# Hybrid sparse attention, memory attention and retention block with gated output projection

A Trainium2 kernel in Tile, and a series of changes to it. Each change is traced through the code, then its result is given.

The kernel normalises x, transposes it into high and low float32r columns, and projects it through weight pieces that the sync queue loads and that are split into two parts before use. Python generators trace the work: `g_stream` issues the projections, while `a_stream` issues the softmax units and then `ret_stream`, with `need` and `done` ordering one against the other. Matmuls and transposes fill PSUM banks of the tags `bS`, `bT`, `bU` and `bG`, which ACT and DVE evacuate, and POOL scales the softmax rows. Each branch result is multiplied by a gate tile `zo[k]`, split again by `og_tile`, and projected by `out_job`. `finish` divides each row by its root mean square, adds the residual and stores it. Slots and semaphores follow from the tracked accesses to each tile.

## The inputs

The reference program's inputs, by name, type and shape:

~~~text
x: float32 [1, 512, 1024]
mem: float32 [1, 256, 1024]
pre_norm_g: float32 [1, 1024]
post_norm_g: float32 [1, 1024]
mem_norm_g: float32 [1, 1024]
w_in: float32 [1, 1024, 6424]
w_mem_kv: float32 [1, 1024, 1024]
nsa_pe_k: float32 [1, 32, 64]
nsa_w1_k: float32 [1, 2048, 128]
nsa_w2_k: float32 [1, 128, 64]
nsa_pe_v: float32 [1, 32, 64]
nsa_w1_v: float32 [1, 2048, 128]
nsa_w2_v: float32 [1, 128, 64]
ret_gn_g: float32 [1, 512]
w_out: float32 [1, 2048, 1024]
~~~

## The kernel

This version passes the check below. Parts that the changes do not touch are left out, as marked.

~~~python
import math
from contextlib import ExitStack
import numpy as np
import concourse.bass as bass
import concourse.tile as tile
from concourse import mybir
F32 = mybir.dt.float32
F32R = mybir.dt.float32r
AF = mybir.ActivationFunctionType
ALU = mybir.AluOpType
AX = mybir.AxisListType
PSUM = bass.MemoryType.PSUM
S = 512
D = 1024
NEG = -3.0e38
EPS = 1e-6
COLS = {}
_o = 0
for _n, _w in (("mq", 512), ("mk", 512), ("mv", 512), ("nq", 512), ("nkc", 128), ("nvc", 128), ("nks", 128),
               ("nvs", 128), ("nkw", 128), ("nvw", 128), ("gate", 24), ("rq", 256), ("rk", 256), ("rv", 512),
               ("cq", 512), ("z", 2048)):
    COLS[_n] = (_o, _w)
    _o += _w
def _win(name, a=0, b=None):
    o, w = COLS[name]
    return ("w_in", o + a, o + (w if b is None else b))
JOBS = [
# ... lines 28 to 51 left out
OUT_ORDER = [4, 5, 6, 7, 0, 1, 2, 3, 12, 13, 14, 15, 8, 9, 10, 11]
def _width(spec):
    return sum(b - a for _, a, b in spec)
# ... lines 55 to 66 left out
PIECES, W_TOTAL = _pieces()
def pack_weights(w_in, w_mem, w1_k, w1_v, w_out):
    src = {"w_in": w_in.reshape(8, 128, -1), "w_mem": w_mem.reshape(8, 128, -1)}
    out = np.empty(W_TOTAL, np.float32)
    for name, spec in JOBS:
# ... lines 72 to 74 left out
        elif isinstance(spec, str):
            full = (w1_k if spec == "w1_k" else w1_v).reshape(16, 128, 128)
        else:
            full = np.concatenate([src[s][:, :, a:b] for s, a, b in spec], axis=2)
        full = full.transpose(1, 0, 2)
# ... lines 80 to 104 left out
            tabs.append(t.reshape(128, 512))
    return consts, np.concatenate(tabs, axis=1).astype(np.float32)
def small_params(mem_g, gn_g, pe_k, pe_v, w2_k, w2_v):
    pes = []
    for pe in (pe_k, pe_v):
        t = pe.reshape(16, 2, 64).transpose(2, 1, 0).reshape(64, 32)
        pes.append(np.concatenate([t, t], axis=0))
    return np.concatenate([mem_g.reshape(8, 128).T, gn_g.reshape(4, 128).T, pes[0], pes[1], w2_k, w2_k, w2_v],
                          axis=1).astype(np.float32)
TILE = dict(schedule_with_timeline_sim=True, auto_bufs=True)
RAWB, WB, PB = 3, 4, 5
SLOTS = 14
PS_BUFS = {"S": 2, "T": 2, "U": 2, "G": 2}
BANKS = {"S": "S", "T": "T", "U": "U", "G": "G", "C": "U"}
OUT_BANKS = ("GGUU", "SSTT")
DT, DV = 3, 2
LATER = 5000
RATIO = (1.9, 2.0, 2.0, 1.3)
def hybrid_kernel(ctx, tc, io):
    nc = tc.nc
    PE, ACT, DVE, POOL = nc.tensor, nc.scalar, nc.vector, nc.gpsimd
    sb = ctx.enter_context(tc.tile_pool(name="sb", bufs=1))
    psum = ctx.enter_context(tc.tile_pool(name="ps", bufs=1, space=PSUM))
    def bank(tag):
        tag = BANKS[tag]
        return psum.tile([128, 512], F32, name="b" + tag, tag="b" + tag, bufs=PS_BUFS[tag])
    def t_(shape, dt, tag, bufs=1):
        return sb.tile(shape, dt, name=tag, tag=tag, bufs=bufs)
    def mm(out, a, b, first, last):
        PE.matmul(out, a, b, start=first, stop=last)
    def cost(n):
        return max(107, 0.4235 * n)
    free = list(range(SLOTS))
    def grab(n):
        while len(free) < n:
            yield ("wait", lambda: len(free) >= n)
        return [free.pop(0) for _ in range(n)]
    def slot(i, shape, dt):
        return sb.tile(shape, dt, name=f"R{i}", tag=f"R{i}", bufs=1)
    done = set()
    pending = []
    acc = {"g": 0.0, "a": 0.0, "r": 1.0, "G": 0.0, "hold": 0.0}
    def later(name):
        pending.append((acc["G"] + LATER, name))
    def need(*names):
        for n in names:
            if n not in done:
                yield ("wait", lambda n=n: n in done)
    consts = t_([128, 512], F32, "consts")
    small = t_([128, 268], F32, "small")
# ... lines 155 to 162 left out
    def plan(*names):
        for i in range(len(PIECES[names[0]])):
            for name in names:
                pindex[name, i] = len(plist)
                plist.append((name, i))
    raw, wt = {}, {}
    state = {"load": 0, "split": 0}
    def load_to(i):
        while state["load"] <= min(i, len(plist) - 1):
            j = state["load"]
            name, k = plist[j]
            off, n = PIECES[name][k]
            raw[j] = t_([128, 1120], F32, "wraw", RAWB)
            nc.sync.dma_start(raw[j][:, :n], io["w"][off:off + 128 * n].rearrange("(p f) -> p f", p=128))
            state["load"] += 1
# ... lines 178 to 190 left out
    def piece(name, k, ahead=2):
        i = pindex[(name, k)]
        load_to(i + ahead + RAWB)
        split_to(i + ahead)
        return wt[i]
    def split_rows(H, L, ps, scale=None):
        if scale is None:
            ACT.copy(H, ps)
            DVE.tensor_tensor(L, ps, H.bitcast(F32), op=ALU.subtract)
        else:
            ACT.activation(H, ps, AF.Copy, scale=scale)
            DVE.scalar_tensor_tensor(L, ps, scale, H.bitcast(F32), op0=ALU.mult, op1=ALU.subtract)
    hH = t_([128, 8, 512], F32R, "hH")
    hL = t_([128, 8, 512], F32R, "hL")
    def row_rstd(xt, junk, st):
        ACT.activation(junk, xt, AF.Square, accum_out=st[:, 0:1])
        ACT.activation(st[:, 1:2], st[:, 0:1], AF.Sqrt, bias=eps, scale=1.0 / D)
        DVE.reciprocal(st[:, 0:1], st[:, 1:2])
    def x_columns(t, xt):
        for c in range(2):
            pT = bank("T")
            for k in range(4):
                kt = 4 * c + k
                PE.transpose(pT[:, 128 * k:128 * k + 128], xt[:, 128 * kt:128 * kt + 128], ident)
            src = pT.rearrange("p (k q) -> p k q", k=4)
            d = (slice(None), slice(4 * c, 4 * c + 4), slice(128 * t, 128 * t + 128))
            split_rows(hH[d], hL[d], src)
    mst = [t_([128, 2], F32, f"mst{t}") for t in range(2)]
    memT = []
    def mem_load(ids):
        xs = []
        for t in range(2):
            xt = slot(ids[t], [128, 1024], F32)
            nc.sync.dma_start(xt, io["mem"][128 * t:128 * t + 128, :])
            xs.append(xt)
        return xs
    def mem_rstd(xs):
        for t in range(2):
            row_rstd(xs[t], xs[t], mst[t])
            yield 0
    mem_x = []
    def mem_scale(ids):
        mem_ids["tmp"] = ids
        mem_x.extend(mem_load(ids))
        for _ in range(4):
            yield 0
        for t in range(2):
            DVE.tensor_scalar(mem_x[t], mem_x[t], mst[t][:, 0:1], None, op0=ALU.mult)
            yield 0
    def mem_columns():
        ids = yield from grab(4)
        mem_ids["x"] = ids
        for k2 in range(4):
            mt = slot(ids[k2], [128, 2, 2, 256], F32R)
            for k in range(2):
                kt = 2 * k2 + k
                pT = bank("T")
                for t in range(2):
                    PE.transpose(pT[:, 128 * t:128 * t + 128], mem_x[t][:, 128 * kt:128 * kt + 128], ident)
                H, L = mt[:, 0, k, :], mt[:, 1, k, :]
                memT.append((H, L))
                ACT.activation(H, pT[:, 0:256], AF.Copy, scale=mem_g[:, kt:kt + 1])
                DVE.scalar_tensor_tensor(L, pT[:, 0:256], mem_g[:, kt:kt + 1], H.bitcast(F32),
                                         op0=ALU.mult, op1=ALU.subtract)
                yield 218
        free.extend(mem_ids["tmp"])
    zo = {}
    def z_evac(k0):
        def evac(m, ps):
            zo[k0 + m] = t_([128, 512], F32, f"zo{k0 + m}")
            ACT.activation(zo[k0 + m], ps, AF.Tanh, scale=0.5)
            DVE.scalar_tensor_tensor(zo[k0 + m], zo[k0 + m], 1.0, ps, op0=ALU.add, op1=ALU.mult)
        return evac
    qtiles, ktiles, vtiles = {}, {}, {}
    def q_pair(keys, ps, scale, sid):
        t = slot(sid, [128, 2, 512], F32R)
        for a in range(2):
            r, o = slice(64 * a, 64 * a + 64), slice(64 - 64 * a, 128 - 64 * a)
            q = t[:, a, :]
            ACT.activation(q[r], ps[r], AF.Copy, scale=scale)
            DVE.scalar_tensor_tensor(q[o], ps[r], scale, q[r].bitcast(F32), op0=ALU.mult, op1=ALU.subtract)
            qtiles[keys[a]] = q
    def k_pair(keys, ps, sids):
        ks = [slot(i, [128, 2, 512], F32R) for i in sids]
        rows = [slice(0, 64), slice(64, 128)]
        for a in range(2):
            ACT.copy(ks[a][rows[a], 0, :], ps[rows[a]])
            DVE.tensor_tensor(ks[a][rows[a], 1, :], ps[rows[a]], ks[a][rows[a], 0, :].bitcast(F32), op=ALU.subtract)
        for a in range(2):
            DVE.tensor_copy(ks[a][rows[1 - a]], ks[a][rows[a]].bitcast(F32))
            ktiles[keys[a]] = ks[a]
    def h_cols(kt):
        return hH[:, kt, :], hL[:, kt, :]
    def m_cols(kt):
        return memT[kt]
    def dim_job(name, cols, N, evac):
        ps = [bank("G") for _ in range(2)]
        for pi in range(2):
            w = piece(name, pi)
            for m in range(2):
                for k in range(4):
                    kt = 4 * pi + k
                    H, L = cols(kt)
                    c = slice(256 * k + 128 * m, 256 * k + 128 * m + 128)
                    mm(ps[m][:, :N], w[:, 0, c], H, kt == 0, False)
                    mm(ps[m][:, :N], w[:, 0, c], L, False, False)
                    mm(ps[m][:, :N], w[:, 1, c], H, False, kt == 7)
                    yield 3 * cost(N)
                if pi == 1:
                    evac(m, ps[m])
                    yield 0
        later(name)
    def tok_tile(name, cols, t, n, evac, ahead=2, then=None):
        ps = bank("G")
        tk = slice(128 * t, 128 * t + 128)
        for pi in range(2):
            w = piece(name, pi, max(ahead - pi, 0))
            for k in range(4):
                kt = 4 * pi + k
                H, L = cols(kt)
# ... lines 311 to 319 left out
    def tok_job(name, cols, ntok, n, evac):
        for t in range(ntok):
            yield from tok_tile(name, cols, t, n, evac)
        later(name)
    def v_evac(sids):
        vs = [slot(i, [128, 2, 4, 128], F32R) for i in sids]
        def evac(t, ps):
            for a in range(2):
                src = ps[:, 128 * a:128 * a + 128].rearrange("p (h d) -> p h d", h=2)
                split_rows(vs[a][:, :, t, 0:64], vs[a][:, :, t, 64:128], src)
        return vs, evac
    gates = t_([128, 4, 24], F32, "gates")
    def nv_evac(sids):
        vs, base = v_evac(sids)
        def evac(t, ps):
            base(t, ps)
            DVE.tensor_copy(gates[:, t, :], ps[:, 256:280])
            if t == 3:
                gt = gates.rearrange("p t c -> p (t c)")
                ACT.activation(gt, gt, AF.Exp, scale=-1.0)
                DVE.tensor_scalar(gt, gt, 2.0, 2.0, op0=ALU.mult, op1=ALU.add)
                DVE.reciprocal(gt, gt)
        return vs, evac
    mk, mv, cq = {}, {}, {}
    def mk_evac(h0, sid):
        tile_ = slot(sid, [128, 2, 2, 256], F32R)
        def evac(m, ps):
            mk[h0 + m] = tile_[:, m]
            split_rows(tile_[:, m, 0, :], tile_[:, m, 1, :], ps[:, 0:256])
        return evac
    def mv_evac(c0, tiles):
        def evac(t, ps):
            mv[t] = tiles[t]
            c = slice(c0, c0 + 256)
            split_rows(tiles[t][:, 0, c], tiles[t][:, 1, c], ps[:, 0:256])
        return evac
    def cq_evac(h0, sids):
        def evac(m, ps):
            q = slot(sids[m], [128, 2, 512], F32R)
            cq[h0 + m] = q
            split_rows(q[:, 0, :], q[:, 1, :], ps, 128.0 ** -0.5)
        return evac
    cmp_f, cmp_hid = {}, {}
    def nkvc_evac(sids):
        def evac(m, ps):
            f = slot(sids[m], [128, 16, 64], F32)
            f4 = f.rearrange("p k (g n) -> p k g n", g=2)
            DVE.memset(f4[:, :, :, 31:32], 0.0)
            tmp = t_([128, 512], F32, "P", PB)
            ACT.copy(tmp, ps)
            pv = tmp.rearrange("p (n c) -> p c n", c=16)
            pe = pe_cols[m].rearrange("p (r k) -> p r k", r=2)
            for g in range(2):
                gs = slice(64 * g, 64 * g + 64)
                for r in range(2):
                    for hf in range(2):
                        ks = slice(8 * hf, 8 * hf + 8)
                        DVE.tensor_tensor(f4[64 * r:64 * r + 64, ks, g, 0:31], pv[gs, r::2, hf:hf + 31],
                                          pe[gs, r, ks][:, :, None].to_broadcast([64, 8, 31]), op=ALU.add)
            cmp_f[m] = (f, sids[m])
        return evac
    def cmp_split(m):
        f, sid = cmp_f[m]
        ids = yield from grab(2)
        fs = [slot(i, [128, 8, 2, 64], F32R) for i in ids]
        for c in range(2):
            fc = f[:, 8 * c:8 * c + 8, :]
            ACT.copy(fs[c][:, :, 0, :], fc)
            DVE.tensor_tensor(fs[c][:, :, 1, :], fc, fs[c][:, :, 0, :].bitcast(F32), op=ALU.subtract)
        free.append(sid)
        cmp_f[m] = (fs, ids)
    def with_cmp(job, name, m):
        ps = None
        fs, ids = cmp_f[m]
        for c in range(2):
            for _ in range(8):
                yield next(job)
            w = piece(name, c)
            if ps is None:
                ps = bank("C")
            for k in range(8):
                mm(ps[:, 0:256], fs[c][:, k, :, :], w[:, :, 128 * k:128 * k + 128], c + k == 0, c + k == 8)
                yield 109
        yield from job
        tmp = t_([64, 256], F32, "P", PB)
        ACT.copy(tmp, ps[64:128, 0:256])
        DVE.tensor_tensor(tmp, ps[0:64, 0:256], tmp, op=ALU.add)
        cmp_hid[m] = t_([64, 128], F32, f"chid{m}")
        DVE.tensor_tensor(cmp_hid[m], tmp[:, 0:128], tmp[:, 128:256], op=ALU.add)
        free.extend(ids)
    def ride(job, rider, start=2, every=3):
        for n, y in enumerate(job):
            yield y
            if n >= start and (n - start) % every == 0:
                r = next(rider, None)
                while isinstance(r, tuple):
                    yield r
                    r = next(rider, None)
                if r:
                    yield r
        yield from rider
    cz, vcz, cids = [], [], []
    def cmp_second():
        ids = yield from grab(2)
        cids.extend(ids)
        for m in range(2):
            ACT.activation(cmp_hid[m], cmp_hid[m], AF.Silu)
        w2 = t_([128, 2, 192], F32R, "P", PB)
        ACT.copy(w2[:, 0, :], w2raw)
        DVE.tensor_tensor(w2[:, 1, :], w2raw, w2[:, 0, :].bitcast(F32), op=ALU.subtract)
        z = slot(ids[0], [128, 2, 2, 224], F32R)
        POOL.memset(z.bitcast(F32), 0.0)
        vz = slot(ids[1], [128, 8, 128], F32R)
        POOL.memset(vz.bitcast(F32), 0.0)
        cz.append(z)
        vcz.append(vz)
        yield 0
        yield 0
        b = bank("C")
        PE.transpose(b[:, 0:64], cmp_hid[0], ident[0:64, 0:64])
        PE.transpose(b[:, 64:128], cmp_hid[1], ident[0:64, 0:64])
        hk = t_([128, 2, 64], F32R, "chk")
        split_rows(hk[:, 0, :], hk[:, 1, :], b[:, 0:64])
        hv = t_([128, 2, 2, 4, 32], F32R, "P", PB)
        for g in range(2):
            src = b[:, 64 + 32 * g:96 + 32 * g][:, None, :].to_broadcast([128, 4, 32])
            split_rows(hv[:, 0, g, :, :], hv[:, 1, g, :, :], src)
        yield 100
        yield 0
        b = bank("C")
        mm(b[:, 0:64], w2[:, 0, 0:128], hk[:, 0, :], True, False)
        mm(b[:, 0:64], w2[:, 0, 0:128], hk[:, 1, :], False, False)
        mm(b[:, 0:64], w2[:, 1, 0:128], hk[:, 0, :], False, True)
        for g in range(2):
            c = slice(64 + 64 * g, 128 + 64 * g)
            mm(b[:, c], hv[:, 0, g, :, :], w2[:, 0, 128:192], True, False)
            mm(b[:, c], hv[:, 0, g, :, :], w2[:, 1, 128:192], False, False)
            mm(b[:, c], hv[:, 1, g, :, :], w2[:, 0, 128:192], False, True)
        src = b[:, 0:64].rearrange("p (g n) -> p g n", g=2)
        split_rows(z[:, :, 0, 96:128], z[:, :, 1, 96:128], src)
# ... lines 460 to 462 left out
            src = b[r, 64:192].rearrange("p (g d) -> p g d", g=2)
            split_rows(vz[r, j::4, 0:64], vz[r, j::4, 64:128], src)
        yield 0
        done.add("CMP")
    ptc = {}
    def cmp_scores(g):
        ids = yield from grab(1)
        ptc[g] = (slot(ids[0], [128, 2, 512], F32R), ids[0])
        z = cz[0]
        sp = bank("C")
        n = 0
        for j in range(4):
            for hl in range(2):
                mm(sp, z[:, g, hl, 96 - 32 * j:224 - 32 * j], qtiles["n", 4 * g + j], n == 0, n == 7)
                n += 1
        sT = t_([128, 512], F32, "P", PB)
        ACT.copy(sT, sp)
        yield 8 * 216
        pT = bank("C")
        for i in range(4):
            PE.transpose(pT[:, 128 * i:128 * i + 128], sT[:, 128 * i:128 * i + 128], ident)
        sc = t_([128, 4, 4, 32], F32, "P", PB)
        for i in range(4):
            DVE.tensor_tensor(sc[:, i], pT[:, 128 * i:128 * i + 128].rearrange("p (j n) -> p j n", j=4),
                              cmpm[:, i:i + 1, :].to_broadcast([128, 4, 32]), op=ALU.add)
        st = t_([128, 2, 16], F32, "cst", 2)
        s16 = sc.rearrange("p i j n -> p (i j) n")
        DVE.tensor_reduce(st[:, 0, :], s16, axis=AX.X, op=ALU.max)
        DVE.tensor_scalar(st[:, 0, :], st[:, 0, :], -1.0e38, None, op0=ALU.max)
        DVE.tensor_tensor(s16, s16, st[:, 0, :][:, :, None].to_broadcast([128, 16, 32]), op=ALU.subtract)
        ACT.activation(s16, s16, AF.Exp)
        DVE.tensor_reduce(st[:, 1, :], s16, axis=AX.X, op=ALU.add)
        DVE.tensor_scalar(st[:, 1, :], st[:, 1, :], 1.0e-30, None, op0=ALU.max)
        DVE.reciprocal(st[:, 1, :], st[:, 1, :])
        gt = gates.rearrange("p i (h b) -> p i h b", b=3)[:, :, 4 * g:4 * g + 4, 0]
        DVE.tensor_tensor(st[:, 1, :].rearrange("p (i j) -> p i j", i=4),
                          st[:, 1, :].rearrange("p (i j) -> p i j", i=4), gt, op=ALU.mult)
        DVE.tensor_tensor(s16, s16, st[:, 1, :][:, :, None].to_broadcast([128, 16, 32]), op=ALU.mult)
        for _ in range(3):
            yield 100
        pT = bank("C")
        for i in range(4):
            PE.transpose(pT[:, 128 * i:128 * i + 128], sc[:, i].rearrange("p j n -> p (j n)"), ident)
        split_rows(ptc[g][0][:, 0, :], ptc[g][0][:, 1, :], pT)
        if g == 1:
            free.append(cids[0])
        done.add(f"PTC{g}")
        yield 436
    rrot, rtab = {}, {}
    def rq_evac(which, sids):
# ... lines 513 to 516 left out
        def evac(t, ps):
            cos = rtab[which][:, 0, t, :].rearrange("p (h c) -> p h c", h=4)
            sin = rtab[which][:, 1, t, :].rearrange("p (h c) -> p h c", h=4)
            src = ps[:, 0:256].rearrange("p (h s c) -> p h s c", h=4, s=2)
            a = rrot[which][:, t]
            b = t_([128, 4, 2, 32], F32, "P", PB)
            DVE.tensor_tensor(a[:, :, 0, :], src[:, :, 0, :], cos, op=ALU.mult)
            DVE.tensor_tensor(a[:, :, 1, :], src[:, :, 0, :], sin, op=ALU.mult)
            DVE.tensor_tensor(b[:, :, 0, :], src[:, :, 1, :], sin, op=ALU.mult)
            DVE.tensor_tensor(b[:, :, 1, :], src[:, :, 1, :], cos, op=ALU.mult)
            DVE.tensor_tensor(a[:, :, 0, :], a[:, :, 0, :], b[:, :, 0, :], op=ALU.subtract)
            DVE.tensor_tensor(a[:, :, 1, :], a[:, :, 1, :], b[:, :, 1, :], op=ALU.add)
        return evac
    def r_transpose(which, sids):
        for pr in range(2):
            pT = bank("T")
            for t in range(4):
                PE.transpose(pT[:, 128 * t:128 * t + 128],
                             rrot[which][:, t, 2 * pr:2 * pr + 2].rearrange("p h s c -> p (h s c)"), ident)
            keys = [("r", 2 * pr), ("r", 2 * pr + 1)]
            if which == 0:
                q_pair(keys, pT, 1.0, sids[pr])
            else:
                k_pair(keys, pT, sids[2 * pr:2 * pr + 2])
            yield 436
    rv = {}
    def rv_evac(c, sids):
        for a in range(2):
            rv[2 * c + a] = slot(sids[a], [128, 4, 2, 128], F32R)
        def evac(t, ps):
            for a in range(2):
                v = rv[2 * c + a]
                split_rows(v[:, t, 0, :], v[:, t, 1, :], ps[:, 128 * a:128 * a + 128])
        return evac
# ... lines 551 to 553 left out
    def og_tile(k):
        pos = OUT_ORDER.index(k)
        if pos < 8:
            if not oH:
                oH.extend(t_([128, 8, 512], F32R, n) for n in ("hH", "hL"))
            H, L = oH[0][:, pos, :], oH[1][:, pos, :]
        else:
            ids = yield from grab(1)
            o = slot(ids[0], [128, 2, 512], F32R)
            H, L = o[:, 0, :], o[:, 1, :]
        ACT.copy(H, zo[k])
        POOL.tensor_tensor(L, zo[k], H.bitcast(F32), op=ALU.subtract)
        og[k] = (H, L)
    def y_evac(c, t, src):
        cs = slice(512 * c, 512 * c + 512)
        junk = t_([128, 512], F32, "P", PB)
        ACT.activation(junk, src, AF.Square, accum_out=ssy[:, t, c:c + 1])
        DVE.tensor_tensor(ys[t][:, cs], src, pg[0][:, cs], op=ALU.mult)
    def finish(t):
        st = t_([128, 2], F32, "fst", 4)
        DVE.tensor_reduce(st[:, 0:1], ssy[:, t, :], axis=AX.X, op=ALU.add)
        ACT.activation(st[:, 1:2], st[:, 0:1], AF.Sqrt, bias=eps, scale=1.0 / D)
        DVE.reciprocal(st[:, 0:1], st[:, 1:2])
        for hf in range(2):
            cs = slice(512 * hf, 512 * hf + 512)
            DVE.scalar_tensor_tensor(ys[t][:, cs], ys[t][:, cs], st[:, 0:1], xres[t][:, cs],
                                     op0=ALU.mult, op1=ALU.add)
            nc.sync.dma_start(io["out"][128 * t:128 * t + 128, cs], ys[t][:, cs])
    def out_prepare():
# ... lines 583 to 586 left out
        for t in range(4):
            xr = t_([128, 1024], F32, "PTH" if t % 2 == 0 else "PTL", 2)
            nc.sync.dma_start(xr, io["x"][128 * t:128 * t + 128, :])
            xres.append(xr)
            ys.append(slot(ids[1 + t], [128, 1024], F32))
    def out_piece(c, ps, t, pi):
        w = piece(f"OUT{c}", pi)
        tk = slice(128 * t, 128 * t + 128)
        for k in range(2):
            kt = 2 * pi + k
            H, L = og[OUT_ORDER[kt]]
            cs = slice(512 * k, 512 * k + 512)
            mm(ps[t], H[:, tk], w[:, 0, cs], kt == 0, False)
            mm(ps[t], H[:, tk], w[:, 1, cs], False, False)
            mm(ps[t], L[:, tk], w[:, 0, cs], False, kt == 15)
            yield 3 * 216
    def out_job(c):
        if c == 0:
            yield from need("SOFTMAX")
        ps = [bank(b) for b in OUT_BANKS[c]]
        tail = 8 if c == 0 else 6
        for pi in range(8):
            for k in OUT_ORDER[2 * pi:min(2 * pi + 4, 16)]:
                if k not in og and (f"O{k}" in done or k in OUT_ORDER[2 * pi:2 * pi + 2]):
                    yield from need(f"O{k}")
                    yield from og_tile(k)
            if pi >= tail:
                continue
            for t in range(4):
                yield from out_piece(c, ps, t, pi)
        if not ys:
            yield from out_prepare()
        for t in range(4):
            for pi in range(tail, 8):
                yield from out_piece(c, ps, t, pi)
            y_evac(c, t, ps[t])
            if c == 1:
                finish(t)
    o_tiles = {}
    def finish_pair(k):
        POOL.tensor_tensor(zo[k], zo[k], o_tiles[k], op=ALU.mult)
        done.add(f"O{k}")
    class Unit:
        npv = 4
        def __init__(u, needs, q, k, v, vh, gate, first, last, cmp_head, out, half, zneed, U, frees=()):
            u.needs, u.q, u.k, u.v, u.vh, u.gate, u.U = needs, q, k, v, vh, gate, U
            u.first, u.last, u.cmp_head, u.out, u.half, u.zneed, u.frees = first, last, cmp_head, out, half, zneed, frees
        def score(u, i, low):
            w = 128 * (i + 1)
            qc = slice(128 * i, 128 * i + 128)
            q, k = qtiles[u.q], ktiles[u.k]
            s = bank("S")
            mm(s[:, :w], q[:, qc], k[:, 0, :w], True, False)
            mm(s[:, :w], q[:, qc], k[:, 1, :w], False, True)
            DVE.tensor_tensor(s[:, qc], s[:, qc], cmask, op=ALU.add)
            st = t_([128, 3], F32, "st", 8)
            DVE.tensor_reduce(st[:, 0:1], s[:, :w], axis=AX.X, op=ALU.max, negate=True)
            p = t_([128, 512], F32, "P", PB)
            ACT.activation(p[:, :w], s[:, :w], AF.Exp, bias=st[:, 0:1], accum_out=st[:, 1:2])
            low()
            DVE.reciprocal(st[:, 2:3], st[:, 1:2])
            if u.gate is None:
                POOL.tensor_scalar(p[:, :w], p[:, :w], st[:, 2:3], 0.5, op0=ALU.mult, op1=ALU.mult)
            else:
                POOL.tensor_scalar(p[:, :w], p[:, :w], st[:, 2:3], gates[:, i, u.gate:u.gate + 1],
                                   op0=ALU.mult, op1=ALU.mult)
            return p, 2 * cost(w)
        def trans(u, i, p):
            if i == 0:
                u.ptH = t_([128, 13, 128], F32R, "PTH", 2)
                u.ptL = t_([128, 13, 128], F32R, "PTL", 2)
            n = i + 1
            pT = bank("T")
            for kt in range(n):
                PE.transpose(pT[:, 128 * kt:128 * kt + 128], p[:, 128 * kt:128 * kt + 128], ident)
            src = pT[:, :128 * n].rearrange("p (a b) -> p a b", a=n)
            dst = slice(i, i + 3 * i + 1, 3)
            H, L = u.ptH[:, dst, :], u.ptL[:, dst, :]
            ACT.copy(H, src)
            return 109 * n, lambda: DVE.tensor_tensor(L, src, H.bitcast(F32), op=ALU.subtract)
        def pv(u, kt):
            if kt == 0 and u.first:
                u.U[0] = bank("U")
            U = u.U[0]
            v = vtiles[u.v]
# ... lines 672 to 677 left out
            if lastmm:
                if u.cmp_head is not None:
# ... lines 680 to 682 left out
                    c += 432
                tmp = t_([64, 512], F32, "P", PB)
                ACT.copy(tmp, U[64:128, :])
                if u.out not in o_tiles:
                    o_tiles[u.out] = t_([128, 512], F32, "o", 2)
                o = o_tiles[u.out]
                DVE.tensor_tensor(o[64 * u.half:64 * u.half + 64, :], U[0:64, :], tmp, op=ALU.add)
                if u.frees:
                    free.extend(u.frees())
            return c
        def final(u):
            if u.last and u.half == 1:
                return u.out
            return None
    class MemUnit:
        npv = 2
        def __init__(u, h, frees=()):
            u.h, u.needs, u.zneed, u.frees = h, ["MV1", "CQ0" if h < 2 else "CQ1", "SM"], "SM", frees
        def score(u, i, low):
            q, k = cq[u.h], mk[u.h]
            qc = slice(128 * i, 128 * i + 128)
            s = bank("S")
            mm(s[:, 0:256], q[:, 0, qc], k[:, 0, :], True, False)
            mm(s[:, 0:256], q[:, 0, qc], k[:, 1, :], False, False)
            mm(s[:, 0:256], q[:, 1, qc], k[:, 0, :], False, True)
            st = t_([128, 3], F32, "st", 8)
            DVE.tensor_reduce(st[:, 0:1], s[:, 0:256], axis=AX.X, op=ALU.max, negate=True)
            p = t_([128, 512], F32, "P", PB)
            ACT.activation(p[:, 0:256], s[:, 0:256], AF.Exp, bias=st[:, 0:1], accum_out=st[:, 1:2])
            low()
            DVE.reciprocal(st[:, 2:3], st[:, 1:2])
            POOL.tensor_scalar(p[:, 0:256], p[:, 0:256], st[:, 2:3], 0.5, op0=ALU.mult, op1=ALU.mult)
            return p, 327
        def trans(u, i, p):
            if i == 0:
                u.ptH = t_([128, 2, 512], F32R, "PTH", 2)
                u.ptL = t_([128, 2, 512], F32R, "PTL", 2)
            pT = bank("T")
            for m in range(2):
                PE.transpose(pT[:, 128 * m:128 * m + 128], p[:, 128 * m:128 * m + 128], ident)
            src = pT[:, 0:256].rearrange("p (a b) -> p a b", a=2)
            qc = slice(128 * i, 128 * i + 128)
            H, L = u.ptH[:, :, qc], u.ptL[:, :, qc]
            ACT.copy(H, src)
            return 218, lambda: DVE.tensor_tensor(L, src, H.bitcast(F32), op=ALU.subtract)
        def pv(u, m):
            if m == 0:
                u.U = bank("U")
            c = slice(128 * u.h, 128 * u.h + 128)
            mm(u.U, mv[m][:, 0, c], u.ptH[:, m, :], m == 0, False)
            mm(u.U, mv[m][:, 0, c], u.ptL[:, m, :], False, False)
            mm(u.U, mv[m][:, 1, c], u.ptH[:, m, :], False, m == 1)
            if m == 1:
                k = 12 + u.h
                DVE.tensor_tensor(zo[k], u.U, zo[k], op=ALU.mult)
                done.add(f"O{k}")
                if u.frees:
                    free.extend(u.frees())
            return 648
        def final(u):
            return None
    def softmax_stream(units):
        steps = [(u, i) for u in units for i in range(4)]
        ps, queue, finals = {}, [], []
        m = 0
        while m < len(steps) + DT or queue or finals:
            while finals and finals[0][0] <= m:
                k, zneed = finals[0][1:]
                yield from need(zneed)
                finish_pair(k)
                finals.pop(0)
            if queue and queue[0][0] <= m:
                _, u, kt = queue.pop(0)
                if kt == 3 and u.last and u.cmp_head is not None:
                    yield from need(f"PTC{u.cmp_head // 4}")
                yield u.pv(kt)
                if kt == u.npv - 1 and u.final() is not None:
                    finals.append((m + 1, u.final(), u.zneed))
            t = m - DT
            low = lambda: None
            if 0 <= t < len(steps):
                u, i = steps[t]
                c, low = u.trans(i, ps.pop(t))
                yield c
                if i == 3:
                    for kt in range(u.npv):
                        queue.append((m + DV + kt, u, kt))
            if m < len(steps):
                u, i = steps[m]
                if i == 0:
                    yield from need(*[n for n in u.needs if isinstance(n, str)])
                    for n in u.needs:
                        if not isinstance(n, str):
                            yield from n()
                p, c = u.score(i, low)
                ps[m] = p
                yield c
            else:
                low()
            m += 1
    def ret_stream():
# ... lines 784 to 790 left out
        for m in range(len(seq) + 2):
            if m < len(seq):
# ... lines 793 to 797 left out
                kc = slice(128 * kt, 128 * kt + 128)
                s = bank("S")
                mm(s[:, :n], k[:, 0, kc], q[:, 128 * kt:512], True, False)
                mm(s[:, :n], k[:, 1, kc], q[:, 128 * kt:512], False, True)
                DVE.tensor_tensor(s[:, 0:128], s[:, 0:128], rmask, op=ALU.mult)
                src = s[:, :n].rearrange("p (a b) -> p a b", b=128)
                b = slice(4 * kt, 4 * kt + 4 - kt)
                split_rows(pts[h][0][:, b, :], pts[h][1][:, b, :], src)
                if kt == 3:
                    free.extend(ret_ids["q"][h // 2:h // 2 + 1] if h % 2 else [])
                    free.append(ret_ids["k"][h])
                yield 2 * cost(n)
            if m >= 2:
                h, i = seq[m - 2]
                if i % 2 == 0:
                    po = bank("T")
                c0 = 256 * (i % 2)
                v = rv[h]
# ... lines 816 to 820 left out
                if i % 2 == 1:
                    pv = po.rearrange("p (a s d) -> p a s d", a=2, s=2)
                    tmp = t_([128, 2, 128], F32, "P", PB)
                    o = oret[h][:, i - 1:i + 1, :]
                    ACT.copy(tmp, pv[:, :, 1, :])
                    DVE.tensor_tensor(o, pv[:, :, 0, :], tmp, op=ALU.add)
                if i == 3:
                    free.append(ret_ids["v"][h])
                    st = t_([128, 4], F32, "rst", 2)
                    o = oret[h]
                    DVE.tensor_reduce(st, o, axis=AX.X, op=ALU.add)
                    DVE.tensor_scalar(st, st, 1.0 / 128, None, op0=ALU.mult)
                    DVE.tensor_tensor(o, o, st[:, :, None].to_broadcast([128, 4, 128]), op=ALU.subtract)
                    for c in range(4):
                        sq = t_([128, 128], F32, "P", PB)
                        ACT.activation(sq, o[:, c, :], AF.Square, accum_out=rvar[:, h, c:c + 1])
        rv_ = rvar.rearrange("p h i -> p (h i)")
        ACT.activation(rv_, rv_, AF.Sqrt, bias=eps, scale=1.0 / 128)
        DVE.reciprocal(rv_, rv_)
        DVE.tensor_scalar(rv_, rv_, 0.5, None, op0=ALU.mult)
        for h in range(4):
            DVE.tensor_tensor(oret[h], oret[h], rvar[:, h, :][:, :, None].to_broadcast([128, 4, 128]), op=ALU.mult)
        yield 3000
        for h in range(4):
            pT = bank("T")
            for i in range(4):
                PE.transpose(pT[:, 128 * i:128 * i + 128], oret[h][:, i, :], ident)
            DVE.scalar_tensor_tensor(zo[8 + h], pT, gn_g[:, h:h + 1], zo[8 + h], op0=ALU.mult, op1=ALU.mult)
            done.add(f"O{8 + h}")
            if h % 2:
                free.append(oids[h // 2])
# ... lines 852 to 854 left out
    def g_stream():
# ... lines 856 to 863 left out
        for t in range(4):
            if t < 3:
                prologue_norm(t + 1)
            yield from tok_tile("NV", h_cols, t, 280, evac, 1 if t < 2 else 2,
                                (lambda: x_columns(t + 1, xx[t + 1])) if t < 3 else None)
        done.add("NV")
        ids = yield from grab(2)
        yield from ride(dim_job("NKVC", h_cols, 512, nkvc_evac(ids)), mem_rstd(mx), 4, 4)
# ... lines 872 to 880 left out
        nsa_ids["q0"], nsa_ids["k"] = q0, kk
        q1 = yield from grab(2)
        nsa_ids["q1"] = q1
        def z_job(n, rider=None):
            grp, c = "NBMR"[n // 2], n % 2
            k0 = {"N": 4, "B": 0, "M": 12, "R": 8}[grp]
            job = dim_job(f"Z{grp}{c}", h_cols, 512, z_evac(k0 + 2 * c))
            yield from ride(job, rider, 1, 3) if rider else job
            if c:
                done.add("S" + grp)
        def bv(c, ids):
            vs, evac = v_evac(ids)
            for a in range(2):
                vtiles["b", 2 * c + a] = vs[a]
                moba_ids[2 * c + a] = [ids[a]]
            yield from tok_job(f"BV{c}", h_cols, 4, 256, evac)
        def bqk(p, ids):
            moba_ids[p] += ids
            def evac(m, ps):
                keys = [("b", 2 * p), ("b", 2 * p + 1)]
                if m == 0:
                    q_pair(keys, ps, 0.125, ids[0])
                else:
                    k_pair(keys, ps, ids[1:])
            yield from dim_job(f"BQK{p}", h_cols, 512, evac)
        def mem_k(ids):
            mem_ids["kv"] = list(ids)
            for c in range(2):
                yield from dim_job(f"MK{c}", m_cols, 256, mk_evac(2 * c, ids[c]))
        def mem_v(ids):
            mem_ids["kv"] += ids
            mvt = [slot(i, [128, 2, 512], F32R) for i in ids]
            for c in range(2):
                yield from tok_job(f"MV{c}", m_cols, 2, 256, mv_evac(256 * c, mvt))
            free.extend(mem_ids["x"])
        def cqs(c, ids):
            mem_ids[c] = ids
            yield from dim_job(f"CQ{c}", h_cols, 512, cq_evac(2 * c, ids))
        tabs = []
        def r_q(ids):
            tabs.append(ids[:2])
            ret_ids["q"] = ids[2:]
            yield from tok_job("RQ", h_cols, 4, 256, rq_evac(0, ids[:2]))
        def r_k(ids):
            tabs.append(ids[:2])
            ret_ids["k"] = ids[2:]
            yield from ride(tok_job("RK", h_cols, 4, 256, rq_evac(1, ids[:2])), r_transpose(0, ret_ids["q"]), 4, 10)
            free.extend(tabs[0])
        def r_v0(ids):
            ret_ids["v"] = list(ids)
            yield from ride(tok_job("RV0", h_cols, 4, 256, rv_evac(0, ids)), r_transpose(1, ret_ids["k"]), 4, 10)
            free.extend(tabs[1])
        def r_v1(ids):
            ret_ids["v"] += ids
            yield from tok_job("RV1", h_cols, 4, 256, rv_evac(1, ids))
# ... lines 936 to 981 left out
    def a_stream():
        yield from need("NKSW")
        yield ("ratio", RATIO[0])
        units = []
        for h in range(8):
            g = h // 4
            U = [None]
            for b in range(2):
# ... lines 990 to 996 left out
                units.append(Unit(needs, ("n", h), ("n", 2 * b + g), ("n", g), b, 3 * h + 1 + b, b == 0, b == 1,
                                  h if b == 1 else None, 4 + h // 2, h % 2, "SN", U, fr))
        moba = []
        for h in range(8):
            fr = (lambda h=h: moba_ids[h // 2]) if h % 2 else ()
            moba.append(Unit([f"BQK{h // 2}", f"BV{h // 4}"], ("b", h), ("b", h), ("b", h // 2), h % 2, None, True,
                             True, None, h // 2, h % 2, "SB", [None], fr))
        mem = []
        for h in range(4):
            fr = (lambda h=h: mem_ids[h // 2] + (mem_ids["kv"] if h == 3 else [])) if h % 2 else ()
            mem.append(MemUnit(h, fr))
        def mark(r):
            yield ("ratio", r)
        moba[0].needs.append(lambda: mark(RATIO[1]))
        mem[0].needs.append(lambda: mark(RATIO[2]))
        yield from softmax_stream(units + moba + mem)
        done.add("SOFTMAX")
        yield ("ratio", RATIO[3])
        yield from ret_stream()
    preg = slot(SLOTS - 1, [128, 1024], F32)
    xx = []
    def prologue_norm(t):
        st = t_([128, 2], F32, "nst", 6)
        junk = slot(SLOTS - 2 - t % 2, [128, 1024], F32)
        row_rstd(xx[t], junk, st)
        DVE.scalar_tensor_tensor(xx[t], xx[t], st[:, 0:1], preg, op0=ALU.mult, op1=ALU.mult)
    plan("NV")
    warm = t_([128, 1], F32, "warm")
    ACT.activation(warm, eps, AF.Sqrt)
    for t in range(4):
        xt = t_([128, 1024], F32, "PTH" if t % 2 == 0 else "PTL", 2)
        nc.sync.dma_start(xt, io["x"][128 * t:128 * t + 128, :])
        xx.append(xt)
# ... lines 1030 to 1043 left out
    def ready(s):
        if s not in streams:
            return False
        if s == "a" and acc["G"] < acc["hold"] and "g" in streams and (wait["g"] is None or wait["g"]()):
            return False
        if wait[s] is not None and not wait[s]():
# ... lines 1050 to 1058 left out
    while streams:
# ... lines 1060 to 1076 left out
        elif y[0] == "wait":
            wait[s] = y[1]
        elif y[0] == "hold":
            acc["hold"] = acc["G"] + y[1]
        else:
            acc.update(g=0.0, a=0.0, r=y[1])
def _inputs(x, mem, pre_norm_g, post_norm_g, mem_norm_g, w_in, w_mem_kv, nsa_pe_k, nsa_w1_k, nsa_w2_k,
# ... lines 1084 to 1098 left out
def kernel(**inputs):
    import concourse.bacc as bacc
    from concourse.bass_utils import run_bass_kernel_spmd
    nc = bacc.Bacc("TRN2", target_bir_lowering=False, num_devices=1)
    arrays, io = {}, {}
    for name, a in _inputs(**inputs).items():
        arrays[f"in_{name}"] = a
        io[name] = nc.dram_tensor(f"in_{name}", a.shape, mybir.dt.from_np(a.dtype), kind="ExternalInput").ap()
    io["out"] = nc.dram_tensor("out_0", (S, D), F32, kind="ExternalOutput").ap()
    with tile.TileContext(nc, **TILE) as tc:
        with ExitStack() as ctx:
            hybrid_kernel(ctx, tc, io)
    r = run_bass_kernel_spmd(nc, [arrays], core_ids=[0])
    return r.results[0]["out_0"].reshape(1, S, D)
~~~

## The check

Each version is built for the chip and then run in the instruction-level simulator with its race detector on. The run must end, and the outputs must be finite and agree with the reference within bounds. A version can fail by a data race (a PSUM bank conflict among them), a semaphore race, a deadlock, NaN or inf, wrong values, a read of memory that it has not written, or a refusal by the build. The simulator fills memory that was never written with NaN and refuses most reads of bytes that still belong to an earlier tile. Tile gives a tile its slot at its first write; tiles of one tag take their slots in the order in which the code first writes them, while other ready work may be reordered; a deadlock over slots is found when the kernel is built.

## Change 1, to the kernel above

~~~diff
--- before.py
+++ after.py
@@ -837,7 +837,6 @@
         rv_ = rvar.rearrange("p h i -> p (h i)")
         ACT.activation(rv_, rv_, AF.Sqrt, bias=eps, scale=1.0 / 128)
         DVE.reciprocal(rv_, rv_)
-        DVE.tensor_scalar(rv_, rv_, 0.5, None, op0=ALU.mult)
         for h in range(4):
             DVE.tensor_tensor(oret[h], oret[h], rvar[:, h, :][:, :, None].to_broadcast([128, 4, 128]), op=ALU.mult)
         yield 3000
~~~

The change deletes the `DVE.tensor_scalar` that multiplied `rv_` by 0.5 in `ret_stream`, between the reciprocal and the scaling of `oret`. Two things are to be checked: whether `rvar` is complete, with its reciprocal ordered before the `oret[h]` multiplies that read it, and whether `oret[h]` times `zo[8 + h]`, as `z_evac` leaves it, equals the normalised value times the SiLU gate.

`rvar[:, h, c:c + 1]` is filled by the `accum_out` of the `AF.Square` activations, once for each of four heads and four blocks. `rv_` is a view of the same tile. `ACT.activation(rv_, rv_, AF.Sqrt, ...)` and `DVE.reciprocal(rv_, rv_)` rewrite it, and four DVE multiplies read `rvar[:, h, :]`. These are tracked accesses to one tile, so the multiplies still follow the reciprocal. Nothing is raced or unwritten here.

`z_evac` stores tanh(z/2) and then (tanh(z/2) + 1)·z, which is 2·z·sigmoid(z), twice the SiLU gate. Every product with `zo` therefore needs one half. `gates` holds 1/(2 + 2e^-x), and the ungated `Unit.score` and `MemUnit.score` multiply by 0.5. `oret` is now divided by its standard deviation alone, so `zo[8]` to `zo[11]` come out at 2 × 1 = 2 times the reference.

Those heads have unit variance after the normalisation, so 4 of the 16 tiles entering `out_job` are full-sized and doubled. `finish` rescales a whole row and cancels only a factor common to all 16, so the output rows are wrong.

Verdict: it gives wrong values.

Result: the version gave wrong values.

~~~text
output 0 (1, 512, 1024): relative error 1.469e-01 (under 2e-2 is asked for); farthest at (0, 497, 798): -5.924368381500244 for -16.072813034057617
~~~

## Change 2, to the kernel above

This one passes the check and is taken as given; a later change starts from it.

~~~diff
--- before.py
+++ after.py
@@ -111,14 +111,13 @@
         pes.append(np.concatenate([t, t], axis=0))
     return np.concatenate([mem_g.reshape(8, 128).T, gn_g.reshape(4, 128).T, pes[0], pes[1], w2_k, w2_k, w2_v],
                           axis=1).astype(np.float32)
-TILE = dict(schedule_with_timeline_sim=True, auto_bufs=True)
-RAWB, WB, PB = 3, 4, 5
+RAWB, WB, PB = 2, 3, 4
 SLOTS = 14
 PS_BUFS = {"S": 2, "T": 2, "U": 2, "G": 2}
 BANKS = {"S": "S", "T": "T", "U": "U", "G": "G", "C": "U"}
 OUT_BANKS = ("GGUU", "SSTT")
 DT, DV = 3, 2
-LATER = 5000
+LATER = 2500
 RATIO = (1.9, 2.0, 2.0, 1.3)
 def hybrid_kernel(ctx, tc, io):
     nc = tc.nc
@@ -1105,7 +1104,7 @@
         arrays[f"in_{name}"] = a
         io[name] = nc.dram_tensor(f"in_{name}", a.shape, mybir.dt.from_np(a.dtype), kind="ExternalInput").ap()
     io["out"] = nc.dram_tensor("out_0", (S, D), F32, kind="ExternalOutput").ap()
-    with tile.TileContext(nc, **TILE) as tc:
+    with tile.TileContext(nc) as tc:
         with ExitStack() as ctx:
             hybrid_kernel(ctx, tc, io)
     r = run_bass_kernel_spmd(nc, [arrays], core_ids=[0])
~~~

## Change 3, on top of change 2

~~~diff
--- before.py
+++ after.py
@@ -257,9 +257,11 @@
     def z_evac(k0):
         def evac(m, ps):
             zo[k0 + m] = t_([128, 512], F32, f"zo{k0 + m}")
-            ACT.activation(zo[k0 + m], ps, AF.Tanh, scale=0.5)
-            DVE.scalar_tensor_tensor(zo[k0 + m], zo[k0 + m], 1.0, ps, op0=ALU.add, op1=ALU.mult)
+            DVE.tensor_copy(zo[k0 + m], ps)
         return evac
+    def silu_batch(ks):
+        for k in ks:
+            ACT.activation(zo[k], zo[k], AF.Silu)
     qtiles, ktiles, vtiles = {}, {}, {}
     def q_pair(keys, ps, scale, sid):
         t = slot(sid, [128, 2, 512], F32R)
@@ -336,7 +338,7 @@
             if t == 3:
                 gt = gates.rearrange("p t c -> p (t c)")
                 ACT.activation(gt, gt, AF.Exp, scale=-1.0)
-                DVE.tensor_scalar(gt, gt, 2.0, 2.0, op0=ALU.mult, op1=ALU.add)
+                DVE.tensor_scalar(gt, gt, 1.0, None, op0=ALU.add)
                 DVE.reciprocal(gt, gt)
         return vs, evac
     mk, mv, cq = {}, {}, {}
@@ -645,7 +647,7 @@
             low()
             DVE.reciprocal(st[:, 2:3], st[:, 1:2])
             if u.gate is None:
-                POOL.tensor_scalar(p[:, :w], p[:, :w], st[:, 2:3], 0.5, op0=ALU.mult, op1=ALU.mult)
+                POOL.tensor_scalar(p[:, :w], p[:, :w], st[:, 2:3], 1.0, op0=ALU.mult, op1=ALU.mult)
             else:
                 POOL.tensor_scalar(p[:, :w], p[:, :w], st[:, 2:3], gates[:, i, u.gate:u.gate + 1],
                                    op0=ALU.mult, op1=ALU.mult)
@@ -710,7 +712,7 @@
             ACT.activation(p[:, 0:256], s[:, 0:256], AF.Exp, bias=st[:, 0:1], accum_out=st[:, 1:2])
             low()
             DVE.reciprocal(st[:, 2:3], st[:, 1:2])
-            POOL.tensor_scalar(p[:, 0:256], p[:, 0:256], st[:, 2:3], 0.5, op0=ALU.mult, op1=ALU.mult)
+            POOL.tensor_scalar(p[:, 0:256], p[:, 0:256], st[:, 2:3], 1.0, op0=ALU.mult, op1=ALU.mult)
             return p, 327
         def trans(u, i, p):
             if i == 0:
@@ -836,7 +838,6 @@
         rv_ = rvar.rearrange("p h i -> p (h i)")
         ACT.activation(rv_, rv_, AF.Sqrt, bias=eps, scale=1.0 / 128)
         DVE.reciprocal(rv_, rv_)
-        DVE.tensor_scalar(rv_, rv_, 0.5, None, op0=ALU.mult)
         for h in range(4):
             DVE.tensor_tensor(oret[h], oret[h], rvar[:, h, :][:, :, None].to_broadcast([128, 4, 128]), op=ALU.mult)
         yield 3000
@@ -886,7 +887,9 @@
             job = dim_job(f"Z{grp}{c}", h_cols, 512, z_evac(k0 + 2 * c))
             yield from ride(job, rider, 1, 3) if rider else job
             if c:
+                silu_batch(range(k0, k0 + 4))
                 done.add("S" + grp)
+                yield ("hold", 5000)
         def bv(c, ids):
             vs, evac = v_evac(ids)
             for a in range(2):
~~~

The change evacuates raw gate projections in `z_evac`, applies `AF.Silu` later in `silu_batch`, adds a hold, and rewrites the halving factors in `gates`, both `score` methods and `ret_stream`. Two things are to be checked: whether every path multiplied by `zo` has lost exactly one factor of one half, and whether every reader of `zo[k]` is ordered after the `silu_batch` that covers it.

`z_evac` now leaves z in `zo[k]`, and `silu_batch` overwrites it with z·sigmoid(z). The earlier pair of instructions gave (tanh(z/2) + 1)·z, which is twice that. `gates` goes from 1/(2 + 2e^-x) to 1/(1 + e^-x), and both gated `Unit` branches and `gt` in `cmp_scores` read that one tile. The ungated `Unit.score` and `MemUnit.score` go from 0.5 to 1.0, and `ret_stream` drops its 0.5 on `rv_`. Each path held one half and now holds none, so every product keeps its value.

`silu_batch(range(k0, k0 + 4))` runs under `if c:`, the point where the earlier version already marked the group's four tiles as evacuated. `done.add("S" + grp)` follows with no yield between. `finish_pair` runs behind `need(zneed)`, `MemUnit` lists "SM" among its needs, and any wait for "SR" wakes after the same two lines. Copy, Silu and product then form a tracked chain on each tile.

The hold stops only stream "a", and only while `wait["g"] is None or wait["g"]()`, so it cannot block both streams.

Verdict: it passes the check.

Result: the version passed the check.

## Change 4, on top of change 3

~~~diff
--- before.py
+++ after.py
@@ -838,6 +838,7 @@
         rv_ = rvar.rearrange("p h i -> p (h i)")
         ACT.activation(rv_, rv_, AF.Sqrt, bias=eps, scale=1.0 / 128)
         DVE.reciprocal(rv_, rv_)
+        DVE.tensor_scalar(rv_, rv_, 0.5, None, op0=ALU.mult)
         for h in range(4):
             DVE.tensor_tensor(oret[h], oret[h], rvar[:, h, :][:, :, None].to_broadcast([128, 4, 128]), op=ALU.mult)
         yield 3000
~~~

The change adds a `DVE.tensor_scalar` in `ret_stream` that multiplies `rv_` by 0.5 in place after the reciprocal. Two things are to be checked: whether the in-place update of `rv_` is ordered between the reciprocal and the `oret[h]` multiplies that read `rvar`, and whether the factor on `oret[h]` matches the scale of `zo[8 + h]` after `z_evac` and `silu_batch`.

`rv_` is a rearranged view of `rvar`. `DVE.reciprocal(rv_, rv_)` writes it, the new `DVE.tensor_scalar` reads and rewrites it, and four `DVE.tensor_tensor` multiplies then read `rvar[:, h, :]`. All touch one tile and are traced in that order, so each read waits for the write before it. The multiplies see exactly half of the reciprocal standard deviation.

In the version it starts from, `z_evac` copies z and `silu_batch` turns it into z·sigmoid(z), so `zo[8 + h]` is the SiLU gate at scale one. The closing `DVE.scalar_tensor_tensor` forms `pT` times `gn_g` times `zo[8 + h]`, with no factor of two left to meet the new 0.5. The four retention tiles become 0.5 × 1 of the reference. The other paths stay at one: `gates` is 1/(1 + e^-x), and both `score` methods use 1.0.

The heads were normalised to unit variance, so 4 of the 16 inputs of `out_job` shrink from full size by half. `finish` removes only a factor shared by the whole row, so the mixture and the output are wrong.

Verdict: it gives wrong values.

Result: the version gave wrong values.

~~~text
output 0 (1, 512, 1024): relative error 2.512e-01 (under 2e-2 is asked for); farthest at (0, 95, 811): -16.1870059967041 for -32.78319549560547
~~~
